# A change to a kernel

A Trainium2 kernel in raw Bass. Each change is traced through the code before it is run; then its result is given, and at the end why.

## The inputs

From the reference program:

~~~python
D_MODEL = 1024
BATCH = 1
SEQ = 256
DEPTH = 2
PLE_DIM = 256
GRID_W = 64
NA_HEADS = 8
NA_HEAD_DIM = 64
NA_ROWS = 8
NA_COLS = 16
NA_BAND = 2 * NA_COLS
NA_NCB = GRID_W // NA_COLS
NA_WIDTH = NA_HEADS * NA_HEAD_DIM
MLA_HEADS = 8
MLA_NOPE = 64
MLA_ROPE = 32
MLA_V = 64
MLA_Q_LORA = 768
MLA_KV_LORA = 256
MLA_WIDTH = MLA_HEADS * MLA_V
ROPE_THETA = 10000.0
Q_BLOCK = 128
N_IN = 3 * NA_WIDTH + MLA_Q_LORA + MLA_KV_LORA + MLA_ROPE + 2 * D_MODEL
D_FF = 2816
N_EXPERTS = 8
TOP_K = 2
D_FF_EXPERT = 3584
N_DENSE = (DEPTH + 1) // 2
N_MOE = DEPTH // 2
DEEPNORM_ALPHA = (2 * DEPTH) ** 0.25
DEEPNORM_BETA = (8 * DEPTH) ** -0.25
LN_EPS = 1e-5
RMS_EPS = 1e-6
MASK_VALUE = -1e30
DEPTH_2 = 1
HEAD_DIM = 64
N_HEADS_A = 4
N_HEADS_C = 4
N_HEADS_D = 4
CONV_CH = 4 * HEAD_DIM
CONV_K = 3
MIX_WIDTH = (N_HEADS_A + N_HEADS_C + N_HEADS_D) * HEAD_DIM + CONV_CH
N_GROUPS = MIX_WIDTH // HEAD_DIM
BLOCK = 128
CMP_LEN = 32
CMP_STRIDE = 16
CMP_HIDDEN = 256
SEL_BLOCK = 64
N_SELECT = 16
def setup_inputs(seed=0):
    out = dict(first_inputs(seed))
    for name, value in second_inputs(seed + 1).items():
        if name != "x":
            out[name + "_2"] = value
    return out
def setup_inputs(seed=0):
    import zlib
    import numpy as np
    out = dict(_drawn_inputs(seed))
    spreads = {}
    factors = {'b_gate': 8.0,
     'q_norm_g': 8.0,
     'w_uq': 2.714,
     'kv_norm_g': 8.0,
     'na_rpb': 8.0,
     'moe_b_router': 3.648,
     'b_gate_2': 8.0,
     'g_q_nsa_2': 8.0,
     'g_k_cmp_2': 8.0,
     'g_k_slc_2': 8.0,
     'g_k_win_2': 8.0,
     'pe_k_cmp_2': 7.783,
     'g_q_dil_2': 8.0,
     'g_k_dil_2': 8.0,
     'g_out_2': 3.729,
     'g_ffn_2': 4.663}
    for name, (base, spread) in spreads.items():
        noise = np.random.default_rng([zlib.crc32(name.encode()), seed]).standard_normal(out[name].shape)
        drawn = base * np.exp(spread * noise) if base else spread * noise
        out[name] = jnp.asarray(drawn.astype(out[name].dtype))
    for name, factor in factors.items():
        out[name] = (out[name] * factor).astype(out[name].dtype)
    return out
~~~

## The kernel

This version passes the check below. Parts that the changes do not touch are left out, as marked.

~~~python
from contextlib import ExitStack
import numpy as np
import concourse.bass as bass
from concourse import mybir
from concourse.alu_op_type import AluOpType as ALU
F32 = mybir.dt.float32
F32R = mybir.dt.float32r
I32 = mybir.dt.int32
U32 = mybir.dt.uint32
ACT = mybir.ActivationFunctionType
AX_X = mybir.AxisListType.X
P = 128
SEQ = 256
QT = SEQ // P
D = 1024
DT = D // P
# ... lines 17 to 33 left out
LAYER_D = QLT + KVLT + 4 + 1 + NOPE_TILES + 2
def rope_row(h):
    return HD * (h % 2) + ROPE * (h // 2 % 2)
FF = 2816
FT = FF // P
EXPERTS, FFE = 8, 3584
# ... lines 40 to 47 left out
FFT2 = 2816 // P
# ... lines 49 to 61 left out
SLOTS, SLOT = 7, 4096
RING = SLOTS - 2
IN_UNITS = 6 + 4 + 8
FIRST_GATE = IN_UNITS - 8
LAT_UNITS = 3
GROUPS_E = FET // 4
CAP = P
PASSES = -(-SEQ // CAP)
# ... lines 70 to 73 left out
        for _ in range(2):
# ... lines 75 to 88 left out
MOE_ORDER = moe_order()
# ... lines 90 to 93 left out
SHORTS = 6
# ... lines 95 to 109 left out
    out, at = {}, 0
# ... lines 111 to 121 left out
def shape_constants():
# ... lines 123 to 164 left out
    past = np.where(key < np.arange(SEQ)[None, None, :], 0.0, MASKED)
    put2("past", np.concatenate([past[:, i, i * P:] for i in range(QT)], axis=1))
    dc = q - (np.arange(N_CMP) * CMP_STRIDE + CMP_LEN - 1)[None, None, :]
    put2("dist_cmp", np.where(dc >= 0, -dc, -far))
    put2("vis_cmp", dc >= 0)
# ... lines 170 to 176 stand in the diff
        def sb(name, shape, dt=F32):
            base_of[name] = -(-nc.sbuf_base // 32) * 32
            return ctx.enter_context(nc.sbuf_tensor(name, shape, dt))
        def parts(name, of, shape, first=0):
            return nc.alloc_sbuf_tensor_at(name, shape, F32R, offset=base_of[of] + 4 * first)
        def sem(name):
            return ctx.enter_context(nc.semaphore(name))
        ring = sb("weight_ring", [P, SLOTS, SLOT])
        x = sb("residual", [P, DT, SEQ])
        z = sb("pre_norm", [P, DT, SEQ])
        work = sb("work", [P, DT, SEQ])
        arena_gate = sb("arena_gate", [P, 4096])
        arena_mla = sb("arena_mla", [P, 4096])
        arena_o = sb("arena_o", [P, 2048])
# ... lines 191 to 193 left out
        std = sb("std", [P, 2, SEQ])
# ... lines 195 to 208 left out
        def tiles(ap, n):
            return ap.rearrange("p (t s) -> p t s", t=n)
# ... lines 211 to 214 left out
        ring_lo = [parts(f"weights_rest{i}", "weight_ring", [P, SLOT], SLOT * i) for i in range(SLOTS)]
# ... lines 216 to 220 left out
        alpha_ident = std[:, 0, 0:P]
        row_stats, row_mean, row_log, row_root = cut(tmp[:, 1, 0:32], [24, 4, 2, 2])
        merged_parts = [parts("merged_short", "arena_mla", [P, DT, SEQ]), parts("merged_rest", "arena_mla", [P, DT, SEQ], 2048)]
        gates = [work, z]
        q_nope, q_rope, k_nope, k_rope = cut(arena_mla, [NOPE_TILES * SEQ, ROPE_TILES * SEQ, NOPE_TILES * SEQ, SEQ])
        q_nope, q_rope, k_nope = tiles(q_nope, NOPE_TILES), tiles(q_rope, ROPE_TILES), tiles(k_nope, NOPE_TILES)
        o_na, o_mla = [tiles(a, 4) for a in cut(arena_o, [1024, 1024])]
        na_bias = arena_bias[:, :].rearrange("p (h j c) -> p h j c", h=NA_H, j=BIAS_ROWS)
        lat, merged = work, work
        k_unturned = z[:, 0, :]
        in_x = [parts(name, "weight_ring", [P, DT, SEQ], SLOT * RING + 2048 * i) for i, name in enumerate(("layer_in_short", "layer_in_rest"))]
# ... lines 232 to 238 stand in the diff
        x_tok = arena_bias[:, 0:2048].rearrange("p (t d) -> p t d", t=QT)
        GROUP_W = 4 * CAP
        x_hi = parts("tokens_short", "arena_mla", [P, DT, CAP])
        x_lo = parts("tokens_rest", "arena_mla", [P, DT, CAP], DT * CAP)
        h_hi = parts("hidden_short", "arena_gate", [P, 2, 4, CAP])
        h_lo = parts("hidden_rest", "arena_gate", [P, 2, 4, CAP], 2 * GROUP_W)
        moe_h = arena_o[:, 0:GROUP_W]
        x_rows = arena_o[:, 512:512 + D]
        first_rows = arena_mla[:, 0:D]
        moe_y = arena_bias[:, 2048:2048 + D]
        shorts = [parts(f"expert_short{i}", of, [P, 2048], first) for i, (of, first) in enumerate(
            (("residual", 0), ("arena_gate", 2048), ("work", 0), ("arena_bias", 0), ("probs", 0), ("arena_mla", 2048)))]
        side_rows = nc.alloc_sbuf_tensor_at("side_rows", [P, D], F32, offset=base_of["std"])
        assert base_of["tmp"] == base_of["std"] + 4 * 2 * SEQ
        picked_rows = [x_rows, side_rows[:, :]]
        pick_gate, put_gate = arena_o[:, 1536:1792].rearrange("p (t c) -> p t c", t=QT), arena_o[:, 1792:2048]
# ... lines 255 to 297 left out
        turn_gates = [small[:, 86 + 4 * i:90 + 4 * i] for i in range(PASSES)]
        last_gate, last_place = small[:, 94:96], route[:, 14:16]
        act_ps = [ctx.enter_context(nc.psum_tensor(f"act_ps{i}", [P, 512], F32)) for i in range(2)]
# ... lines 301 to 308 left out
        first_weights, consts_loaded = sem("first_weights"), sem("consts_loaded")
        bias_loaded, bias_masked = sem("bias_loaded"), sem("bias_masked")
        const2_loaded = sem("const2_loaded")
        weights_here = [sem(f"weights_here{i}") for i in range(RING)]
        act_tile_ready, act_tile_done = sem("act_tile_ready"), sem("act_tile_done")
# ... lines 314 to 319 stand in the diff
        in2_x_short, in2_x_split, in2_act_short, in2_dve_short, in2_w_split = (
            sem("in2_x_short"), sem("in2_x_split"), sem("in2_act_short"), sem("in2_dve_short"), sem("in2_w_split"))
        in_x_short, in_x_split, in_w_short, in_w_split = (
            sem("in_x_short"), sem("in_x_split"), sem("in_w_short"), sem("in_w_split"))
        merged_short, merged_split = sem("merged_short"), sem("merged_split")
        act_w_short, pool_w_short, dve_w_short = sem("act_w_short"), sem("pool_w_short"), sem("dve_w_short")
        pool_w_split, dve_w_split = sem("pool_w_split"), sem("dve_w_split")
        ffn_h_short, ffn_h_ready = sem("ffn_h_short"), sem("ffn_h_ready")
# ... lines 328 to 407 left out
        def ffn_units(f_tiles, n):
            a, d, w, units = n.a, n.d, n.w, []
            for i, (kind, g) in enumerate(ffn_order(f_tiles)):
                if kind == "pair":
                    a, d = a + 2, d + 2
                    units += [("w1", n.block + i, 0, g, (act_tile_ready, a)), ("w3", n.block + i, 1, g, (dve_tile_ready, d))]
                else:
                    for c in range(min(4, f_tiles - 4 * g) // 2):
                        w += 1
                        units.append(("w2", n.block + i, c, 2 * g + c, (down_used, w)))
            return units
# ... lines 419 to 440 left out
        ffn_first = [loads_of(plan)]
# ... lines 442 to 461 left out
        for at, (dmas, what) in enumerate(plan):
# ... lines 463 to 470 left out
        total = n
# ... lines 472 to 480 left out
        def in_units(l):
            units = []
            for i in range(IN_UNITS):
# ... lines 484 to 486 left out
                used = (act_tile_ready, a + 2 * (c + 1))
                if i in (2, 3):
                    used = dve_tile_ready, d + 2 * (c + 1)
                elif i == 4:
                    used = values_unit_used, l + 1
                elif i == 5:
                    used = act_tile_ready, a + 2
# ... lines 494 to 555 left out
        block = ctx.enter_context(nc.Block())
        @block.sync
        def _(sp):
            def load(i):
                dmas, _ = blocks[i]
                for dst, src in dmas(ring[:, i % RING, :]):
                    sp.dma_start(dst, src).then_inc(weights_here[i % RING], 16)
            def load_expert_block(e, b, base):
                kind, g = MOE_ORDER[b]
# ... lines 565 to 567 left out
            def load_experts(turn):
# ... lines 569 to 575 left out
                def rest(e):
# ... lines 577 to 616 left out
        def _(pool):
# ... lines 618 to 629 left out
            for l in range(LAYERS):
# ... lines 631 to 635 left out
                for i in POOL_UNITS:
                    block, c, _ = units[i]
# ... lines 638 to 708 left out
        def _(pe):
# ... lines 710 to 716 left out
            def act_bank():
                i = n.a
                n.a += 1
                if i >= 2:
                    pe.wait_ge(act_tile_done, i - 1)
                return act_ps[i % 2]
            def dve_bank():
                i = n.d
                n.d += 1
                if i >= 2:
                    pe.wait_ge(dve_tile_done, i - 1)
# ... lines 728 to 736 left out
            def feature_tiles(what, w, rhs, tile=P, after=None):
                for j in range(w.shape[2] // tile):
                    out = act_bank() if what == "A" else dve_bank()
                    m = product(out[0:tile, 0:SEQ], cols(w, j * tile, (j + 1) * tile), rhs, after=after if j == 0 else None)
                    m.then_inc(act_tile_ready if what == "A" else dve_tile_ready, 1)
# ... lines 742 to 745 left out
            def norm_sum(matrix, src, after=None):
                product(act_bank()[:, 0:SEQ], [matrix] * len(src), src, after=after).then_inc(act_tile_ready, 1)
# ... lines 748 to 801 left out
                            m = nc.tensor.matmul(out_ps[j["at"], p % 2 * SEQ + skip:(p % 2 + 1) * SEQ], j["v"][i], probsT[0:ks, b, i, 0:SEQ - skip],
                                                 start=i == 0, stop=two[0]["causal"] or i == tiles_k - 1, skip_group_check=skip > 0)
# ... lines 804 to 814 left out
            def split_product(out, w, at, x_parts, first_k=0):
                short, rest = w
                steps = short.shape[1]
                for k in range(steps):
                    for i, (a, x_part) in enumerate(((short, 0), (short, 1), (rest, 0))):
                        m = nc.tensor.matmul(out, a[:, k, at], x_parts[x_part][:, first_k + k, :], start=(k == i == 0),
                                             stop=(k == steps - 1 and i == 2))
                return m
# ... lines 823 to 830 left out
            def merged_rows(l, after):
                for u in range(4):
                    block, c, _ = layer_units(l)[u]
                    pe.wait_ge(*layer_unit_split(l, u))
                    short, rest = tiles(ff_w[u % 2][:, :], 4), tiles(ring_lo[block % RING][:, c * 2048:(c + 1) * 2048], 4)
# ... lines 836 to 846 left out
            def ple_rows(l, after, beside=None):
                for i in range(4, 8):
                    block, c, _ = layer_units(l)[i]
                    pe.wait_ge(*layer_unit_split(l, i))
                    short, rest = tiles(ff_w[i % 2][:, :], 4), tiles(ring_lo[block % RING][:, c * 2048:(c + 1) * 2048], 4)
                    if c == 0:
                        banks = [act_bank(), act_bank()]
                    for r, bank in enumerate(banks):
                        for k in range(4):
                            if i < 6 and r == 0:
                                pe.wait_ge(*after(4 * c + k))
                            for p, (a, w) in enumerate(((0, short), (1, short), (0, rest))):
                                m = nc.tensor.matmul(bank[:, :], ff_x[a][:, 4 * c + k, r * P:(r + 1) * P], w[:, k, :],
                                                     start=(c == k == p == 0), stop=(c == 1 and k == 3 and p == 2))
                        if c:
                            m.then_inc(act_tile_ready, 1)
# ... lines 863 to 867 left out
            def turn_x(l):
                for i in range(QT):
                    for half in range(2):
                        bank = act_bank()
# ... lines 872 to 877 stand in the diff
                banks = [act_bank(), act_bank()]
# ... lines 879 to 887 stand in the diff
                units = ffn_units(f_tiles, n)
                for u, (kind, block, c, pair, _) in enumerate(units):
                    pe.wait_ge(ffn_w_split, n.unit + u + 1)
                    half = slice(c * 2048, (c + 1) * 2048)
                    short, rest = ff_w[u % 2][:, :], ring_lo[block % RING][:, half]
                    if kind == "w2":
                        pe.wait_ge(ffn_h_ready, n.pair + pair + 1)
                        short, rest = tiles(short, 2), tiles(rest, 2)
                        for b in range(4):
                            r, half = slice(b // 2 * P, (b // 2 + 1) * P), slice(b % 2 * 512, (b % 2 + 1) * 512)
                            for k in range(2):
                                for i, (w, h) in enumerate(((short, 0), (short, 1), (rest, 0))):
                                    m = nc.tensor.matmul(acc_ps[b][:, :], ff_h[h][:, pair % 4, k, r], w[:, k, half],
                                                         start=(pair == k == i == 0 and not after), stop=(2 * pair + k == f_tiles - 1 and i == 2),
                                                         skip_group_check=True)
                            if 2 * pair + 2 == f_tiles and b < 3:
                                m.then_inc(acc_ready, 1)
                        m.then_inc(down_used, 1)
                        n.w += 1
                    else:
                        short, rest = tiles(short, DT), tiles(rest, DT)
                        if u == 0 and after:
                            first_gate_tiles((short, rest), after)
                            turned_residual(3, const("ident"))
                            continue
# ... lines 913 to 919 stand in the diff
                n.pair += f_tiles // 2
            def experts(turn):
                base = EXPERTS * turn
                def tokens(it, rows=x_rows):
# ... lines 924 to 927 left out
                def up(it, kind, g, c):
                    u = moe_unit_of(kind, g, c)
                    slot, half = unit_half(u)
                    bank = act_ps[kind == "w3"]
                    if c == 0 and g >= 1:
                        pe.wait_ge(moe_silu_done if kind == "w1" else moe_h_full, it * GROUPS_E + g)
                    if kind == "w1" and g == 0:
                        pe.wait_ge(moe_x_ready, 2 * it + c + 1)
                    pe.wait_ge(*rest_ready(u, it))
                    short, rest = tiles(shorts[u % SHORTS][:, :], 4), tiles(ring_lo[slot][:, half], 4)
# ... lines 938 to 948 left out
                def down(it, g, c):
# ... lines 950 to 956 left out
                    short, rest = tiles(shorts[u % SHORTS][:, :], 2), tiles(ring_lo[slot][:, half], 2)
# ... lines 958 to 990 left out
                else:
                    pe.wait_ge(first_rows_here, 16)
                    tokens(0, first_rows)
                    pe.wait_ge(act_tile_done, n.a)
                    pe.wait_ge(dve_tile_done, n.d)
# ... lines 996 to 1014 left out
            def first_pieces(k):
                if k == DT // 2:
                    pe.wait_ge(weights_here[0], 32)
                return x_here[k // (DT // 2)], 16
            for l in range(LAYERS):
# ... lines 1020 to 1025 left out
                def in_weights(i):
                    block, c, _ = in_units(l)[i]
# ... lines 1028 to 1031 left out
                for i in range(-LAT_UNITS if l else 0, 0):
                    w = in_weights(i)
                    for j in range(2):
                        split_product(dve_bank()[:, 0:SEQ], w, slice(j * P, (j + 1) * P), in_x).then_inc(dve_tile_ready, 1)
                if l:
                    n.block += 2
                for i in range(4):
                    w = in_weights(i)
                    for j in range(2):
                        bank = act_bank() if i < 2 else dve_bank()
                        split_product(bank[:, 0:SEQ], w, slice(j * P, (j + 1) * P), in_x)\
                            .then_inc(act_tile_ready if i < 2 else dve_tile_ready, 1)
# ... lines 1044 to 1052 left out
                for c in range(2):
                    short, rest = in_weights(4 + c)
                    for i in range(QT):
# ... lines 1056 to 1059 left out
                        if c:
                            m.then_inc(act_tile_ready, 1)
# ... lines 1062 to 1066 left out
                for i in (6, 7, 8):
                    w = in_weights(i)
                    for j in range(2):
                        split_product(act_bank()[:, 0:SEQ], w, slice(j * P, (j + 1) * P), lat_x).then_inc(act_tile_ready, 1)
                w = in_weights(9)
                n.block += 3
                for j in range(NOPE_TILES):
                    split_product(dve_bank()[:, 0:SEQ], w, slice(j * P, (j + 1) * P), lat_x, first_k=QLT).then_inc(dve_tile_ready, 1)
# ... lines 1075 to 1135 left out
                        nc.tensor.matmul(bank[:, 0:8], const("before"), sel[:, 0, 0:EXPERTS], start=True, stop=True)
# ... lines 1137 to 1171 left out
            def in2_unit(u):
                block, c, _ = in2_units[u]
# ... lines 1174 to 1235 left out
            def turn_hidden():
                pe.wait_ge(act_tile_done, n.a)
                for at in hid_at:
# ... lines 1239 to 1242 left out
                    m.then_inc(act_tile_ready, 1)
            def compressed():
                w2_k, w2_v = [tiles(a, 2) for a in cut(arena_bias[:, CONST2_N:CONST2_N + 6 * HD], [4 * HD, 2 * HD])]
                pe.wait_ge(act_tile_done, n.a)
                bank = act_bank()
                product(bank[:, 0:N_CMP], k_tiles(w2_k, 2), [hid[:, i, :] for i in range(2)])
                product(bank[0:N_CMP, HD:2 * HD], [hid[:, 2 + i, :] for i in range(2)], k_tiles(w2_v, 2)).then_inc(act_tile_ready, 1)
            mix_w = []
            def mix(group, js):
# ... lines 1252 to 1255 left out
                for j in js:
                    for i in range(2):
# ... lines 1258 to 1260 left out
                        m = nc.tensor.matmul(mix_ps[j // 2][:, j % 2 * SEQ:(j % 2 + 1) * SEQ], mix_w[j // 4][:, k, j % 4 * P:(j % 4 + 1) * P],
                                             work[:, k, :], start=first and i == 0 and j % 2 == 0, stop=last and i == 1,
                                             skip_group_check=True)
                    if last and j % 2:
                        m.then_inc(mix_ready, 1)
            def split_mix(group, js, u):
# ... lines 1267 to 1270 left out
                short, rest = tiles(mix_w_parts[u], 4), tiles(ring_lo[block % RING][:, c * 2048:(c + 1) * 2048], 4)
                for j in js:
                    for i in range(2):
                        for p, (w, part) in enumerate(((short, 0), (short, 1), (rest, 0))):
                            m = nc.tensor.matmul(mix_ps[j // 2][:, j % 2 * SEQ:(j % 2 + 1) * SEQ],
                                                 w[:, 2 * group + i - 4 * c, j % 4 * P:(j % 4 + 1) * P], mix_x[group][part][:, i, :],
                                                 start=first and i == p == 0 and j % 2 == 0, stop=last and i == 1 and p == 2,
                                                 skip_group_check=True)
                    if last and j % 2:
                        m.then_inc(mix_ready, 1)
            def side(p):
# ... lines 1282 to 1304 left out
                elif p == 6:
# ... lines 1306 to 1308 left out
                    pe.wait_ge(dve_tile_done, n.d - 1)
                    mix(GROUP_CONV, range(2 - 2 * held, 4 - 2 * held))
                    pe.wait_ge(dve_tile_done, n.d)
# ... lines 1312 to 1331 left out
        def _(act):
            n = Counts()
            def ready():
                i = n.a
                n.a += 1
                act.wait_ge(act_tile_ready, i + 1)
                return act_ps[i % 2]
            def read(out, func, rows=slice(0, P), width=SEQ, **kw):
                bank = ready()
                nc.scalar.activation(out, bank[rows, 0:width], func, **kw).then_inc(act_tile_done, 1)
# ... lines 1342 to 1345 left out
            def inverse_root_of_sum(two, scale, eps, done):
                read(two[:, 0, :], ACT.Ln, bias=const(eps), scale=scale)
                act.wait_ge(act_tile_done, n.a)
# ... lines 1349 to 1364 left out
            def attention(first, pairs, fill, between=None):
# ... lines 1366 to 1377 left out
                def copy(a):
# ... lines 1379 to 1383 left out
                    nc.scalar.activation(probsT[0:ks, a % 2, :, :].rearrange("p t s -> p (t s)")[:, 0:width],
                                         turn_ps[0:ks, 0:width], ACT.Copy).then_inc(probsT_copied, 1)
                for p in range(pairs + 1):
# ... lines 1387 to 1391 left out
                        copy(at - 1)
                        if between:
                            between(p, 1)
                    if p < pairs:
# ... lines 1396 to 1408 stand in the diff
            def expert_short(it, u, free=True):
                slot, half = unit_half(u)
                b = u // 2
                if u % 2 == 0:
# ... lines 1413 to 1415 left out
                nc.scalar.activation(shorts[u % SHORTS][:, :], ring[:, slot, half], ACT.Copy).then_inc(moe_w_short, 1)
            def load_rows(e, turn):
                act.dma_start(x_rows[:, :], rows_in.rearrange("(n r) d -> n r d", r=CAP)[PASSES * e + turn]).then_inc(x_rows_here, 16)
            def tokens_short(q, half):
                act.wait_ge(x_rows_turned, q + 1)
                nc.scalar.activation(x_hi[:, 4 * half:4 * half + 4, :].rearrange("p k s -> p (k s)"),
                                     job_ps[half][:, 0:GROUP_W], ACT.Copy).then_inc(moe_x_short, 1)
            def experts(turn):
                base = EXPERTS * turn
                def silu(it, g):
                    act.wait_ge(moe_unit_done, it * UNITS + (moe_unit_of("w1", g, 1) + 1))
                    nc.scalar.activation(moe_h[0:CAP, :], act_ps[0][0:CAP, 0:GROUP_W], ACT.Silu).then_inc(moe_silu_done, 1)
# ... lines 1428 to 1431 left out
                def one(it, e, last):
                    nc.scalar.activation(silu_table[:, 0:1], const("one"), ACT.Silu)
                    for u in range(UNITS):
# ... lines 1435 to 1446 left out
                        if u == UNITS - 1 and last:
                            nc.scalar.activation(moe_y[0:CAP, 0:512], dve_ps[0][0:CAP, :], ACT.Copy).then_inc(last_y[0], 1)
# ... lines 1449 to 1471 left out
            def latent_short(l, i):
                block, c, _ = in_units(l)[i]
# ... lines 1474 to 1482 left out
            for l in range(LAYERS):
# ... lines 1484 to 1486 left out
                act.wait_ge(dve_tile_done, d_tiles + QLT + KVLT)
# ... lines 1488 to 1494 left out
                def in_short(i):
                    block, c, _ = in_units(l)[i]
# ... lines 1497 to 1515 left out
                def gate_tiles(p):
                    for s in (2 * p, 2 * p + 1):
                        read(gates[s // DT][:, s % DT, :], ACT.Identity, bias=param("b_gate")[:, l * 16 + s:l * 16 + s + 1])
                        if p + 2 < layer_pairs:
                            block, c, _ = in_units(l)[FIRST_GATE + p + 2]
# ... lines 1521 to 1523 left out
                            nc.scalar.activation(tiles(in_w[p % 2][:, :], DT)[:, :, at], tiles(ring[:, block % RING, half], DT)[:, :, at],
                                                 ACT.Copy).then_inc(gate_w_short, 1)
                attention(layer_pairs * l, layer_pairs, gate_tiles)
                act.wait_ge(act_tile_done, n.a)
                for g in gates:
                    nc.scalar.activation(g[:, :, :], g[:, :, :], ACT.Sigmoid).then_inc(merge_gates_ready, 1)
                nc.scalar.activation(alpha_ident, const("ident"), ACT.Copy, scale=ALPHA).then_inc(alpha_ready, 1)
                units = layer_units(l)
                def short_w(i):
                    block, c, _ = units[i]
# ... lines 1534 to 1539 left out
                d_ln = d_tiles + LAYER_D + 2 * DT
                def embedding(*js):
                    for j in js:
                        read(embedded[j % 2][:, j // 2 * 512:(j // 2 + 1) * 512], ACT.Copy, width=512)
# ... lines 1544 to 1551 left out
                def gate_rows(j):
                    read(ple_gates[l][:, j % 2, j // 2 * 512:(j // 2 + 1) * 512], ACT.Sigmoid, width=512)
                if l == 0:
                    for j in range(4):
                        gate_rows(j)
                    for i in range(QT):
# ... lines 1558 to 1564 stand in the diff
                        for half in range(2):
                            read(x_tok[:, i, half * 512:(half + 1) * 512], ACT.Copy, width=512)
                    act.wait_ge(routed, 1)
                    nc.scalar.activation(route[:, 2:4], route[:, 0:2], ACT.Exp).then_inc(exp_gap, 1)
                    act.wait_ge(act_tile_done, n.a)
                    nc.scalar.activation(z_rows, x_tok, ACT.Copy, scale=ALPHA).then_inc(rows_scaled, 1)
# ... lines 1571 to 1604 left out
            def rooted(a, done):
                act.wait_ge(act_tile_done, n.a)
# ... lines 1607 to 1612 left out
            def in2_short(u):
                block, c, _ = in2_units[u]
# ... lines 1615 to 1632 left out
            def stick_logs(pair):
                act.wait_ge(dve_tile_done, d_stick + 2 * pair + 2)
# ... lines 1635 to 1642 left out
            def stick_exp(pair):
                act.wait_ge(dve_tile_done, d_stick + 6 + 2 * pair)
# ... lines 1645 to 1648 left out
            def mix_short(u):
                block, c = mix_units[u]
                act.wait_ge(*weights_landed(block))
                nc.scalar.activation(mix_w_parts[u], ring[:, block % RING, c * 2048:(c + 1) * 2048], ACT.Copy).then_inc(mix_w_short, 1)
# ... lines 1653 to 1655 left out
            def side(p):
# ... lines 1657 to 1660 left out
                elif p == 1:
                    act.wait_ge(act_tile_done, n.a)
# ... lines 1663 to 1673 left out
                elif p == 3:
# ... lines 1675 to 1677 left out
                    nc.scalar.activation(gu[:, :, 2:2 + SEQ], tiles(bank[:, :], 2), ACT.Copy).then_inc(act_tile_done, 1)
# ... lines 1679 to 1685 left out
                elif p == 5:
# ... lines 1687 to 1691 left out
                    nc.scalar.activation(v_cmp[0:N_CMP, :], bank[0:N_CMP, HD:2 * HD], ACT.Copy).then_inc(act_tile_done, 1)
                    act.wait_ge(act_tile_done, n.a)
# ... lines 1694 to 1698 left out
                elif p == 6:
                    act.wait_ge(dve_tile_done, d_stick + 9)
# ... lines 1701 to 1717 left out
            first_block = ffn_first[1]
            def ffn_short(u):
                act.wait_ge(*weights_landed(first_block))
                nc.scalar.activation(ff_w[u][:, :], ring[:, first_block % RING, u * 2048:(u + 1) * 2048], ACT.Copy).then_inc(ffn_w_short, 1)
# ... lines 1722 to 1724 left out
            ffn_short(1)
            for i, (j0, j1) in enumerate(LAST_STEPS):
                act.wait_ge(x_mixed, i + 1)
                square(z[:, j0:j1, :], x[:, j0:j1, :], x_mixed_squared)
            mix_root()
# ... lines 1730 to 1736 stand in the diff
            n = Counts()
            V = nc.vector
            def ready():
                i = n.d
                n.d += 1
                dve.wait_ge(dve_tile_ready, i + 1)
                return dve_ps[i % 2]
# ... lines 1744 to 1747 left out
            def copy(out, rows=slice(0, P), width=SEQ):
                V.tensor_copy(out, ready()[rows, 0:width]).then_inc(dve_tile_done, 1)
# ... lines 1750 to 1761 left out
            def second_norm(l, summed):
                for b in range(4):
                    dve.wait_ge(*summed(b))
                    V.tensor_tensor(row_part(b), row_part(b), acc_ps[b][:, :], ALU.add).then_inc(z_ready, 1)
# ... lines 1766 to 1784 left out
            def split_x(l, j):
                if j < DT:
                    dve.wait_ge(x_ready, 2 * DT * l + j + 1)
                    V.tensor_copy(ff_x[0][:, j, :], x[:, j, :]).then_inc(ffn_x_short, 1)
# ... lines 1789 to 1796 left out
            def attention(first, pairs, between=None, fill=None, ahead=None):
                def maxima(a):
# ... lines 1799 to 1826 left out
                    V.tensor_scalar(neg_max[:, b, :], rinv[:, b, :], -(j["slope"] or 1.0), None, ALU.mult).then_inc(max_ready, 1)
# ... lines 1828 to 1847 left out
                def output(p):
# ... lines 1849 to 1851 left out
                    if j["add"]:
                        dve.wait_ge(out_copied, p)
                        V.tensor_tensor(j["out"], j["out"], src, ALU.add).then_inc(out_copied, 1)
                    else:
                        V.tensor_copy(j["out"], src).then_inc(out_copied, 1)
                for p in range(pairs + 1):
                    at = 2 * (first + p)
                    if p < pairs:
# ... lines 1860 to 1864 left out
                            between(p)
                        normalise(at)
                        normalise(at + 1)
                        if fill:
# ... lines 1869 to 1875 stand in the diff
            def split_in_w(l, i):
                units = in_units(l)
                block, c, _ = units[i]
                dve.wait_ge(*weights_landed(block))
# ... lines 1880 to 1882 left out
                V.tensor_copy(in_w[i % 2][:, :], ring[:, block % RING, half]).then_inc(in_w_short, 1)
                dve.wait_ge(in_w_short, 6 * l + i + 1)
                V.tensor_tensor(ring_lo[block % RING][:, half], ring[:, block % RING, half], in_w[i % 2][:, :], ALU.subtract)\
                    .then_inc(in_w_split, 1)
            def in_rest(l, i):
                block, c, _ = in_units(l)[i]
# ... lines 1889 to 1891 left out
                V.tensor_tensor(ring_lo[block % RING][:, half], ring[:, block % RING, half], in_w[i % 2][:, 0:width], ALU.subtract)\
                    .then_inc(in_w_split, 1)
            def latent_rest(l, i):
                block, c, _ = in_units(l)[i]
                half = slice(c * 2048, (c + 1) * 2048)
                dve.wait_ge(lat_w_short, 6 * l + i + LAT_UNITS + 1)
                V.tensor_tensor(ring_lo[block % RING][:, half], ring[:, block % RING, half], in_w[i % 2][:, :], ALU.subtract)\
                    .then_inc(in_w_split, 1)
            def gate_rest(l, p):
                block, c, _ = in_units(l)[FIRST_GATE + p]
                dve.wait_ge(gate_w_short, 12 * l + 2 * (p - 1))
                half = slice(c * 2048, (c + 1) * 2048)
                V.tensor_tensor(ring_lo[block % RING][:, half], ring[:, block % RING, half], in_w[p % 2][:, :], ALU.subtract)\
                    .then_inc(in_w_split, 1)
            def split_layer_w(l, i):
                units = layer_units(l)
                block, c, _ = units[i]
                dve.wait_ge(*weights_landed(block))
                dve.wait_ge(*units[i - 2][2])
                half = slice(c * 2048, (c + 1) * 2048)
                V.tensor_copy(ff_w[i % 2][:, :], ring[:, block % RING, half]).then_inc(dve_w_short, 1)
                dve.wait_ge(dve_w_short, layer_unit_split(l, i)[1])
# ... lines 1914 to 1955 stand in the diff
                return at
            def router():
                bank = ready()
                V.tensor_tensor(logits, tiles(bank[:, 0:16], QT),
                                param("router_b").unsqueeze(1).to_broadcast([P, QT, 8]), ALU.add).then_inc(dve_tile_done, 1)
                dve.wait_ge(dve_tile_done, n.d)
# ... lines 1962 to 1974 left out
                V.tensor_tensor(sel[:, :, :], onehot[:, 0], onehot[:, 1], ALU.add).then_inc(sel_ready, 1)
# ... lines 1976 to 1978 left out
                V.tensor_reduce(route[:, 12:13], bank[:, 16:24], AX_X, ALU.max).then_inc(dve_tile_done, 1)
                dve.wait_ge(dve_tile_done, n.d)
# ... lines 1981 to 2000 left out
            def experts(turn):
                base = EXPERTS * turn
                def hidden(it, g):
                    dve.wait_ge(moe_silu_done, it * GROUPS_E + (g + 1))
                    dve.wait_ge(moe_unit_done, it * UNITS + (moe_unit_of("w3", g, 1) + 1))
# ... lines 2006 to 2011 left out
                def last_rows(it, u):
# ... lines 2013 to 2020 left out
                    if u in ROWS_SUMMED:
# ... lines 2022 to 2024 left out
                        V.scalar_tensor_tensor(own, x_rows, g[:, i:i + 1], own, ALU.mult, ALU.add).then_inc(y_weighed, 1)
# ... lines 2026 to 2052 left out
                dve.wait_ge(moe_unit_done, (base + EXPERTS) * UNITS)
# ... lines 2054 to 2235 left out
            def in2_rest(u):
                block, c, _ = in2_units[u]
# ... lines 2238 to 2292 left out
            def split_group(i, group):
                short, rest = mix_x[group]
# ... lines 2295 to 2383 left out
def lay_out(inputs):
# ... lines 2385 to 2392 left out
    parts = {
# ... lines 2394 to 2440 left out
~~~

## The check

Each version is built for the chip and then run in the instruction-level simulator with its race detector on. The run must end, and the outputs must be finite and agree with the reference within bounds. A version can fail by a data race, a semaphore race, a deadlock, NaN or inf, wrong values, a read of memory that it has not written, or a refusal by the build. The simulator fills memory that was never written with NaN and refuses most reads of bytes that still belong to an earlier tile.

## Change 1, to the kernel above

~~~diff
--- before.py
+++ after.py
@@ -170,7 +170,7 @@
     return c, c2
 class Counts:
     def __init__(self):
-        self.a = self.d = self.w = self.m = self.u = self.block = self.unit = self.pair = self.step = 0
+        self.ffn = self.a = self.d = self.w = self.m = self.u = self.block = self.unit = self.pair = self.step = 0
 def build(nc, t):
     with ExitStack() as ctx:
         base_of = {}
@@ -232,7 +232,10 @@
         lat_x = [parts("latents_short", "arena_o", [P, DT, SEQ]), parts("latents_rest", "probs", [P, DT, SEQ])]
         in_w = [parts(f"layer_weights_short{b}", "weight_ring", [P, 2048], SLOT * (RING + 1) + 2048 * b) for b in range(2)]
         ff_silu = arena_mla[:, 2048:3072].rearrange("p (b s) -> p b s", b=2)
-        ff_x = [parts("ffn_in_short", "work", [P, DT, SEQ]), parts("ffn_in_rest", "arena_o", [P, DT, SEQ])]
+        assert base_of["arena_o"] == base_of["work"] + 5 * 4 * DT * SEQ
+        ff_x_both = parts("ffn_in_both", "work", [P, 6, DT * SEQ])[:, 0:6:5, :]
+        ff_up = std[:, :, :].rearrange("p t s -> p (t s)")
+        ff_x = [tiles(ff_x_both[:, i, :], DT) for i in range(2)]
         ff_h = [parts("ffn_hidden_short", "arena_mla", [P, 4, 2, SEQ]), parts("ffn_hidden_rest", "probs", [P, 4, 2, SEQ])]
         assert base_of["probsT"] == base_of["probs"] + 4 * QT * 2 * SEQ
         ff_w = [parts(f"ffn_weights_short{b}", "arena_gate", [P, 2048], 2048 * (1 - b)) for b in range(2)]
@@ -314,6 +317,7 @@
         dve_tile_ready, dve_tile_done = sem("dve_tile_ready"), sem("dve_tile_done")
         down_used = sem("down_used")
         ffn_w_short, ffn_w_split = sem("ffn_w_short"), sem("ffn_w_split")
+        ffn_next_short, ffn_silu_done, ffn_h_full = sem("ffn_next_short"), sem("ffn_silu_done"), sem("ffn_h_full")
         ffn_x_short, ffn_x_split = sem("ffn_x_short"), sem("ffn_x_split")
         gate_w_short = sem("gate_w_short")
         values_unit_used, lat_short_ready, lat_w_short = sem("values_unit_used"), sem("lat_short_ready"), sem("lat_w_short")
@@ -872,6 +876,16 @@
                         for k in range(4):
                             m = nc.tensor.transpose(bank[:, k * P:(k + 1) * P], x[:, 4 * half + k, i * P:(i + 1) * P], const("ident"))
                         m.then_inc(act_tile_ready, 1)
+            def half_terms(bank, w, at, k):
+                short, rest = w
+                both = ff_x_both[:, :, k * SEQ:(k + 1) * SEQ]
+                if k:
+                    nc.tensor.matmul(bank[:, 0:SEQ], rest[:, k, at], ff_x[0][:, k, :], start=False, stop=True, skip_group_check=True)
+                m = nc.tensor.matmul(tiles(bank[:, :], 2), short[:, k, at], both, start=k == 0, stop=True,
+                                     skip_group_check=k > 0)
+                if k == 0:
+                    nc.tensor.matmul(bank[:, 0:SEQ], rest[:, k, at], ff_x[0][:, k, :], start=False, stop=True, skip_group_check=True)
+                return m
             def first_gate_tiles(w, after):
                 for b in range(3):
                     turned_residual(b, const("ident"))
@@ -879,9 +893,7 @@
                 for k in range(DT):
                     pe.wait_ge(*after(k))
                     for j, bank in enumerate(banks):
-                        for i, (a, x_part) in enumerate(((w[0], 0), (w[0], 1), (w[1], 0))):
-                            m = nc.tensor.matmul(bank[:, 0:SEQ], a[:, k, j * P:(j + 1) * P], ff_x[x_part][:, k, :],
-                                                 start=(k == i == 0), stop=(k == DT - 1 and i == 2))
+                        m = half_terms(bank, w, slice(j * P, (j + 1) * P), k)
                         if k == DT - 1:
                             m.then_inc(act_tile_ready, 1)
             def swiglu(f_tiles, after):
@@ -913,7 +925,8 @@
                         for j in range(2):
                             at = slice(j * P, (j + 1) * P)
                             bank = act_bank() if kind == "w1" else dve_bank()
-                            m = split_product(bank[:, 0:SEQ], (short, rest), at, ff_x)
+                            for k in range(DT):
+                                m = half_terms(bank, (short, rest), at, k)
                             m.then_inc(act_tile_ready if kind == "w1" else dve_tile_ready, 1)
                 n.block += len(ffn_order(f_tiles))
                 n.unit += len(units)
@@ -1396,13 +1409,21 @@
                         exp(at)
                         exp(at + 1)
                         fill(p)
-            def swiglu(f_tiles, clear=False):
-                for f in range(f_tiles):
-                    if f % 2 == 0 and n.pair >= 2:
-                        act.wait_ge(ffn_h_ready, n.pair - 1)
-                    n.pair += f % 2
-                    read(ff_silu[:, f // 2 % 2, f % 2 * SEQ:(f % 2 + 1) * SEQ], ACT.Silu)
-                    if clear and f < EXPERTS * PASSES:
+            def swiglu(units, clear=False):
+                for u, (kind, _, _, pair, used) in enumerate(units):
+                    if u + 2 < len(units):
+                        _, block, c, _, _ = units[u + 2]
+                        act.wait_ge(weights_here[block % RING], 32 * (block // RING + 1))
+                        act.wait_ge(*used)
+                        nc.scalar.activation(ff_w[u % 2][:, :], ring[:, block % RING, c * 2048:(c + 1) * 2048], ACT.Copy)\
+                            .then_inc(ffn_next_short, 1)
+                    if kind != "w1":
+                        continue
+                    n.a += 2
+                    act.wait_ge(act_tile_done, n.a)
+                    h = ff_silu[:, pair % 2, :]
+                    nc.scalar.activation(h, h, ACT.Silu).then_inc(ffn_silu_done, 1)
+                    for f in (2 * pair, 2 * pair + 1) if clear and 2 * pair < EXPERTS * PASSES else ():
                         group = slice(f * CAP, (f + 1) * CAP)
                         act.dma_start(rows_in[group, :], clear_rows).then_inc(rows_cleared, 16)
                         act.dma_start(rows_out[group, :], clear_rows).then_inc(rows_cleared if f else y_stored, 16)
@@ -1558,7 +1579,9 @@
                         for half in range(2):
                             read(z_rows[:, i, half * 512:(half + 1) * 512], ACT.Copy, width=512, scale=ALPHA)
                     act.wait_ge(rows_clear, 1)
-                    swiglu(FT, True)
+                    at = Counts()
+                    at.a, at.d, at.block = n.a, d_ln, ffn_first[0]
+                    swiglu(ffn_units(FT, at), True)
                     d_tiles = d_ln + FT
                 else:
                     for i in range(QT):
@@ -1730,7 +1753,9 @@
             for j in range(DT):
                 act.wait_ge(rms_ready, DT + j + 1)
                 nc.scalar.activation(ff_x[0][:, j, :], z[:, j, :], ACT.Copy).then_inc(ffn_x_short, 1)
-            swiglu(FFT2)
+            at = Counts()
+            at.a, at.d, at.w, at.block = n.a, total.d - FFT2, total.w - FFT2 // 2, first_block
+            swiglu(ffn_units(FFT2, at))
             assert n.a == total.a
         @block.vector
         def _(dve):
@@ -1869,7 +1894,14 @@
                             fill(p)
                     if p:
                         output(first + p - 1)
+            def halves_of(bank):
+                return bank[:, :].rearrange("p (h s) -> p s h", h=2)
             a_tiles = [0]
+            def act_ready():
+                i = a_tiles[0]
+                a_tiles[0] += 1
+                dve.wait_ge(act_tile_ready, i + 1)
+                return act_ps[i % 2]
             def act_tiles(k):
                 a_tiles[0] += k
                 dve.wait_ge(act_tile_done, a_tiles[0])
@@ -1914,42 +1946,53 @@
                 V.tensor_tensor(ring_lo[block % RING][:, half], ring[:, block % RING, half], ff_w[i % 2][:, :], ALU.subtract)\
                     .then_inc(dve_w_split, 1)
             def split_w(units, u):
-                if u >= len(units):
-                    return
                 _, block, c, _, _ = units[u]
                 dve.wait_ge(weights_here[block % RING], 32 * (block // RING + 1))
-                if u >= 2:
-                    dve.wait_ge(*units[u - 2][4])
                 half = slice(c * 2048, (c + 1) * 2048)
                 V.tensor_copy(ff_w[u % 2][:, :], ring[:, block % RING, half]).then_inc(ffn_w_short, 1)
                 rest_of_w(units, u)
             def rest_of_w(units, u):
+                if u >= len(units):
+                    return
                 _, block, c, _, _ = units[u]
                 half = slice(c * 2048, (c + 1) * 2048)
-                dve.wait_ge(ffn_w_short, n.unit + u + 1)
+                if u < 2:
+                    dve.wait_ge(ffn_w_short, n.ffn * 2 + u + 1)
+                else:
+                    dve.wait_ge(ffn_next_short, n.unit + u - 1)
                 V.tensor_tensor(ring_lo[block % RING][:, half], ring[:, block % RING, half], ff_w[u % 2][:, :], ALU.subtract)\
                     .then_inc(ffn_w_split, 1)
             def swiglu(units):
                 w_first = [sem_value for kind, _, _, pair, (_, sem_value) in units if kind == "w2" and pair == 0][0]
                 for u, (kind, _, _, pair, _) in enumerate(units):
+                    h = ff_silu[:, pair % 2, :]
                     if kind == "w1":
-                        n_act = 2
+                        if n.pair >= 2:
+                            dve.wait_ge(ffn_h_ready, n.pair - 1)
+                        for j in range(2):
+                            bank = act_ready()
+                            V.tensor_reduce(h[:, j * SEQ:(j + 1) * SEQ], halves_of(bank), AX_X, ALU.add).then_inc(act_tile_done, 1)
                     elif kind == "w3":
-                        act_tiles(n_act)
-                        h = ff_silu[:, pair % 2, :]
+                        if n.pair >= 1:
+                            dve.wait_ge(ffn_h_full, n.pair)
                         for j in range(2):
-                            part = h[:, j * SEQ:(j + 1) * SEQ]
-                            V.tensor_tensor(part, ready()[:, 0:SEQ], part, ALU.mult).then_inc(dve_tile_done, 1)
+                            bank = ready()
+                            V.tensor_reduce(ff_up[:, j * SEQ:(j + 1) * SEQ], halves_of(bank), AX_X, ALU.add).then_inc(dve_tile_done, 1)
                         dve.wait_ge(dve_tile_done, n.d)
+                        n.pair += 1
+                        dve.wait_ge(ffn_silu_done, n.pair)
+                        V.tensor_tensor(h, ff_up, h, ALU.mult).then_inc(ffn_h_full, 1)
+                    rest_of_w(units, u + 2)
+                    if kind == "w3":
                         if pair >= 4:
                             dve.wait_ge(down_used, w_first + pair - 4)
                         short, rest = [a[:, pair % 4].rearrange("p f s -> p (f s)") for a in ff_h]
+                        dve.wait_ge(ffn_h_full, n.pair)
                         V.tensor_copy(short, h).then_inc(ffn_h_short, 1)
-                        n.pair += 1
                         dve.wait_ge(ffn_h_short, n.pair)
                         V.tensor_tensor(rest, h, short, ALU.subtract).then_inc(ffn_h_ready, 1)
-                    split_w(units, u + 2)
-                n.unit += len(units)
+                n.unit += len(units) - 2
+                n.ffn += 1
             def counts(block):
                 at = Counts()
                 at.a, at.d, at.w, at.block = a_tiles[0], n.d, n.w, block
~~~

### Trace

1. Hunks in order.
- `Counts` gains `ffn`.
- `ff_x` becomes two views of `ff_x_both`, one F32R tensor at `work` with rows 0 and 5; `ff_up` aliases `std`.
- New semaphores `ffn_next_short`, `ffn_silu_done`, `ffn_h_full`.
- PE: `half_terms` writes all 512 columns of a bank; used in `first_gate_tiles` and `swiglu`.
- ScalarE `swiglu`: copies `ff_w` for unit u+2, runs Silu in place on `ff_silu`.
- Two ScalarE call sites build `ffn_units` from a fresh `Counts`.
- VectorE: `halves_of`, `act_ready`.
- VectorE: `split_w`, `rest_of_w`, `swiglu` rewritten; `n.unit` grows by `len(units) - 2`.

2. Is `ff_x_both` placed correctly? `work` is 8·256·4 = 8192 B, `arena_gate` 16384, `arena_mla` 16384: 40960 = 5·4·8·256, so the assert holds. Row 5 covers bytes 40960..49152, exactly `arena_o` (2048·4 B). The step of 10240 elements fits 16 bits. `ff_x[0]` and `ff_x[1]` name the same bytes as before, so their writers are unchanged.

3. Are the sums in `half_terms` right? At k=0 the 512-column matmul has `start=True`, clears the bank's bits and writes both halves; `rest·x_short` then adds to columns 0:256. For k=1..7 the rest term comes first and the wide matmul last, so the `m` that increments at k=7 is the last issued; the Trainium skill, PSUM — Partial Sum Buffer, states that matmuls complete in program order and that the last flag has no effect on the bits. 512 fp32 columns are one bank. The two banks of `first_gate_tiles` are distinct, so neither start clears the other. `halves_of` as `p s h` reduced along X adds the halves, with one PSUM input on VectorE. Values agree.

4. Is `ff_w[u % 2]` overwritten while in use? ScalarE at step u does `act.wait_ge(*used)`, the count of unit u's last matmul, before writing `ff_w[u % 2]` for u+2. PE ran unit u only after `ffn_w_split >= n.unit + u + 1`, which follows VectorE's read of that buffer in `rest_of_w`. Both readers are behind the wait. For u=0, `first_gate_tiles` increments `act_tile_ready` twice at k=7, reaching a+2. In the last call `total.w - FFT2 // 2` is 11 below the end, matching 11 w2 units for 22 tiles.

5. `ffn_next_short` count. With U units (11 pairs: 22 + 11 = 33), ScalarE increments 31 times per FFN; the copy for unit v is number v−1. VectorE waits `n.unit + u - 1`: first FFN u=2 needs 1, u=32 needs 31; `n.unit` becomes 31; second FFN u=2 needs 32. These match. `ffn_w_short` now receives 2 per FFN, waited as 1, 2 then 3, 4 through `n.ffn * 2 + u + 1`; ScalarE's `ffn_short` gives 3 and 4. `ffn_w_split` still gets 33 per FFN, which PE's own `n.unit` expects. The callers for u=0,1 are left out.

6. Who increments `act_tile_done`? Inside the FFN only VectorE's reduces do, two per w1 unit. Its first reduce follows `act_tile_ready >= a+1`; PE took those banks after `act_tile_done >= i - 1`, that is a−1 for bank index a and a for index a+1. In `first_gate_tiles` both banks are taken before any gate matmul, so ScalarE's last increment (value a) precedes VectorE's first. After the FFN, ScalarE's next read of index a+22 needs only done ≥ a+21 on PE, but ScalarE itself has passed `act.wait_ge(act_tile_done, n.a)` with a+22 at the last w1. The two sources never overlap.

7. `ff_silu` slot `pair % 2`, pairs 0, 1, 2. VectorE writes it at w1; ScalarE waits `act_tile_done >= n.a`, both reduces, and applies Silu; VectorE waits `ffn_silu_done >= n.pair` (after the increment, pair+1) and `dve_tile_done >= n.d`, multiplies, waits `ffn_h_full`, copies, waits `ffn_h_short`, subtracts. At w1 of pair 2 `n.pair` is 2 and `ffn_h_ready >= 1` covers pair 0's last read. In the second FFN `n.pair` starts at 11; ≥10 is waited for slot 0, whose last user is pair 10, increment number 11. Is that short by one? Pair 10's subtract reads slot 0; w1 of the next FFN writes slot 0 having waited only for 10 directly. Between them, PE's w2 unit 10 waits `ffn_h_ready >= n.pair + pair + 1` = 11, and the reduce waits on `act_tile_ready` from a later matmul. The chain covers it.

8. `ff_up` on `std`: who else holds those bytes? `alpha_ident = std[:, 0, 0:P]` is there. The printed FFN calls use `turned_residual(b, const("ident"))`, not `alpha_ident`. The first write to `ff_up` follows `dve_tile_ready` from w3 matmuls, which come after every earlier PE instruction and after the `after(k)` waits on the normalised input, so earlier norm users of `std` feeding `ff_x` are finished. Pair p+1's write waits `ffn_h_full >= n.pair`, the multiply that read it. `clear_rows` is read by ScalarE's DMAs during the first FFN; its definition is left out, so its bytes cannot be compared with `std`. Later writers of `std` and `side_rows` sit behind the FFN's w2 results; some of their lines are left out too.

9. Can the queues block each other? Units w1(0), w3(0), then w1(1), w3(1) if pairs lead. ScalarE step 0: waits PE unit 0, copies unit 2, waits two reduces, Silu. VectorE step 0: reduces, then `rest_of_w(2)` needs copy 1, already issued. PE unit 1 needs only split 2. VectorE step 1: reduces, multiply, `rest_of_w(3)` needs ScalarE step 1, which needs PE unit 1, done. For a w2 unit u, VectorE's `rest_of_w(u+2)` needs ScalarE after PE's unit u, which needs `ffn_h_ready` from an earlier w3 step. If w2 is unit u+1 right after w3 at u, `rest_of_w(u+2)` needs PE unit u only, then h is produced. The old code waited on `units[u - 2][4]` at the same point, so the dependency is merely routed through ScalarE. The block for u+2 loads when the block five earlier is used. The clearing DMAs cover f=0..15 for 2·pair < 16, the same 16 groups.

10. Wait removed from `split_w`: `units[u - 2][4]` for u ≥ 2 moved to ScalarE's `used`; `weights_here` for u ≥ 2 reaches VectorE's write of `ring_lo` through `ffn_next_short`. ScalarE's old `ffn_h_ready` wait moved to VectorE's w1 step. `d_ln` as `at.d` fits `d_tiles = d_ln + FT`.

11. Weighing. Addresses, PSUM flags, semaphore counts and queue order all close on printed lines. The riskiest new access is the write of `ff_up` into `std`, closed within the loop by `dve.wait_ge(ffn_h_full, n.pair)` and against earlier users by the PE chain of step 8; next comes ScalarE's write of `ff_w`, closed by `act.wait_ge(*used)`. The residual doubt lies in unprinted users of `std` and in the group check on `start=False` after `stop=True`, which carry `skip_group_check`. The version is expected to pass.

Verdict before the run: it passes the check (chance of passing: 66 in 100).

### Result

The version passed the check. It also gave the right result on a Trainium2 chip.

## Why change 1 passed

A near version read memory that it had not written, or went out of bounds:

~~~text
RuntimeError: Attempt to read data for sbuf tensor ffn_in_both_64 (id: 39) accessed memory that's potentially conflicting with
  - ffn_in_short_65 (line 181, 
~~~

From that version to this one:

~~~diff
--- before.py
+++ after.py
@@ -236,5 +236,5 @@
         ff_x_both = parts("ffn_in_both", "work", [P, 6, DT * SEQ])[:, 0:6:5, :]
         ff_up = std[:, :, :].rearrange("p t s -> p (t s)")
-        ff_x = [parts("ffn_in_short", "work", [P, DT, SEQ]), parts("ffn_in_rest", "arena_o", [P, DT, SEQ])]
+        ff_x = [tiles(ff_x_both[:, i, :], DT) for i in range(2)]
         ff_h = [parts("ffn_hidden_short", "arena_mla", [P, 4, 2, SEQ]), parts("ffn_hidden_rest", "probs", [P, 4, 2, SEQ])]
         assert base_of["probsT"] == base_of["probs"] + 4 * QT * 2 * SEQ
@@ -881,9 +881,9 @@
                 both = ff_x_both[:, :, k * SEQ:(k + 1) * SEQ]
                 if k:
-                    nc.tensor.matmul(bank[:, 0:SEQ], rest[:, k, at], ff_x[0][:, k, :], start=False, stop=False, skip_group_check=True)
-                m = nc.tensor.matmul(tiles(bank[:, :], 2), short[:, k, at], both, start=k == 0, stop=k == DT - 1,
+                    nc.tensor.matmul(bank[:, 0:SEQ], rest[:, k, at], ff_x[0][:, k, :], start=False, stop=True, skip_group_check=True)
+                m = nc.tensor.matmul(tiles(bank[:, :], 2), short[:, k, at], both, start=k == 0, stop=True,
                                      skip_group_check=k > 0)
                 if k == 0:
-                    nc.tensor.matmul(bank[:, 0:SEQ], rest[:, k, at], ff_x[0][:, k, :], start=False, stop=False, skip_group_check=True)
+                    nc.tensor.matmul(bank[:, 0:SEQ], rest[:, k, at], ff_x[0][:, k, :], start=False, stop=True, skip_group_check=True)
                 return m
             def first_gate_tiles(w, after):
~~~

The most fragile place is the name under which the FFN input is read. `half_terms` reads `both = ff_x_both[:, :, k * SEQ:(k + 1) * SEQ]`, a view of the new tensor `ffn_in_both`: row 0 lies on `work`, row 5 lies 5·8192 = 40960 B further, on `arena_o`. The writers, such as `V.tensor_copy(ff_x[0][:, j, :], x[:, j, :])`, go through `ff_x`. The line `ff_x = [tiles(ff_x_both[:, i, :], DT) for i in range(2)]` makes those writes land under `ffn_in_both` as well.

The near version kept `parts("ffn_in_short", "work", ...)` and `parts("ffn_in_rest", "arena_o", ...)`. The addresses were the same, but the bytes belonged to `ffn_in_short` when `ffn_in_both` was read, and the message names those two tensors. The reader was likely the 512-column matmul on `both`; the message names no instruction. The diff also changes the `stop` flags of three matmuls, which do not alter the SBUF tensor that is read; the `ff_x` line is the one that removes this fault.

The rule comes from the message: a read is, in most cases, refused while the bytes belong to another tensor's write. The kernel before the change had the same `parts` line safely, because writers and readers all used `ffn_in_short` and `ffn_in_rest`. On a chip the near version would likely read the right bytes, since the addresses agree (not run).

The trace in hindsight. Step 2 held the deciding line but argued from addresses ("name the same bytes as before"); the near version had the same bytes and failed, so the shared tensor name was what mattered. Step 11 ranked `ff_up` riskiest instead.

Step 9 is false in "at the same point": the old `split_w(units, u + 2)` followed the `ffn_h_ready` subtract, while `rest_of_w(units, u + 2)` precedes it in a w3 step. Its "PE unit 1 needs only split 2" is also too strong: that w3 unit takes `dve_bank()`, which waits on `dve_tile_done`.

Step 6's "never overlap" is shown only for calls with `after`; the call sites are left out. Steps 5, 8 and 9 also rested on left-out lines, so step 11 is false in saying that semaphore counts and queue order all close on printed lines. The result settles the doubts on `std`, `clear_rows` and the group check.

To carry over. When a change lays a new tensor over existing SBUF bytes so that one operand spans two buffers, check that the writers of those bytes write through the new tensor too; equal addresses under another name do not, in most cases, satisfy the simulator.
